# A change to a kernel

A Trainium2 kernel in raw Bass. Each change is traced through the code before it is run; then its result is given, and at the end why.

## The inputs

From the reference program:

~~~python
D_MODEL = 1024
BATCH = 1
SEQ = 256
DEPTH = 2
CHUNK = 64
N_A_LAYERS = DEPTH // 2
N_B_LAYERS = DEPTH - N_A_LAYERS
MIX_WIDTH = D_MODEL
MEM_TOKENS = 256
MEM_HEADS = 4
MEM_WIDTH = D_MODEL // 4
MEM_HEAD_DIM = MEM_WIDTH // MEM_HEADS
A_WIDTH = MIX_WIDTH - MEM_WIDTH
A_HEADS = 4
A_HEAD_DIM = A_WIDTH // A_HEADS
A_CONV = 4
B_HEAD_DIM = 64
B_HEADS = A_WIDTH // B_HEAD_DIM
B_WIDTH = B_HEADS * B_HEAD_DIM
BAND_CHUNKS = 9
BAND = BAND_CHUNKS * CHUNK
KV_PAD = BAND - CHUNK
MAX_REL = 128
REL_SIZE = MAX_REL + CHUNK
D_FF = ((8 * D_MODEL // 3 + 127) // 128) * 128
FFN_CONV = 3
A_IN = 4 * A_WIDTH + 2 * A_HEADS + MEM_WIDTH
B_IN = B_WIDTH + MEM_WIDTH
EPS = 1e-6
D_FF_2 = 2816
N_NORMS = 6
HEAD_DIM = 64
CONV_CH = 512
CONV_K = 31
SWA_HQ = 8
SWA_HKV = 2
SWA_G = SWA_HQ // SWA_HKV
WINDOW = 128
BLK = 128
FOX_H = 16
AB_IN = 2 * CONV_CH + SWA_HQ * HEAD_DIM + 2 * SWA_HKV * HEAD_DIM
AB_OUT = CONV_CH + SWA_HQ * HEAD_DIM
FOX_IN = 3 * FOX_H * HEAD_DIM + FOX_H
NEG = -1e30
def setup_inputs(seed=0):
    out = dict(first_inputs(seed))
    for name, value in second_inputs(seed + 1).items():
        if name != "x":
            out[name + "_2"] = value
    return out
def setup_inputs(seed=0):
    import zlib
    import numpy as np
    out = dict(_drawn_inputs(seed))
    spreads = {}
    factors = {'a_conv_b': 5.126, 'ffn_conv_b': 3.146, 'conv_ln_b_2': 3.628}
    for name, (base, spread) in spreads.items():
        noise = np.random.default_rng([zlib.crc32(name.encode()), seed]).standard_normal(out[name].shape)
        drawn = base * np.exp(spread * noise) if base else spread * noise
        out[name] = __import__('jax').numpy.asarray(drawn.astype(out[name].dtype))
    for name, factor in factors.items():
        out[name] = (out[name] * factor).astype(out[name].dtype)
    return out
~~~

## The kernel

This version passes the check below. Parts that the changes do not touch are left out, as marked.

~~~python
from contextlib import ExitStack
import concourse.bass as bass
from concourse import mybir
F32 = mybir.dt.float32
F32R = mybir.dt.float32r
BF16 = mybir.dt.bfloat16
ALU = mybir.AluOpType
ACT = mybir.ActivationFunctionType
AXX = mybir.AxisListType.X
P = 128
D = 1024
NCH = D // P
SEQ = 256
NTB = SEQ // P
HALF = 512
RING = 10
SLOTE = 1056
# ... lines 18 to 23 left out
A_WIDTH = 768
A_HEADS = 4
A_DH = A_WIDTH // A_HEADS
ACH = A_WIDTH // P
VA = A_DH + 1
DH = 64
B_HEADS = 12
REL = 192
CHUNK = 64
MEM_HEADS = 4
# ... lines 34 to 41 left out
CAUSAL = 3 * P
GATES = 2 * A_HEADS
# ... lines 44 to 53 stand in the diff
    GROUPS[("ffn", f)] = (FFN_AT[f], 4, 512)
def gate_slots(f, s):
    return FFN_AT[f] + 4 + 6 * (s - 1)
def down_slots(f, s):
# ... lines 58 to 74 stand in the diff
POST = 4
FINAL = EV[1]
FREED = {}
def count_releases():
    n = 0
    for name in ORDER:
# ... lines 81 to 85 left out
        if name[0] == "ffn":
            for s in range(1, STEPS):
                for part in range(2):
                    t = gate_slots(name[1], s) + 2 * part
# ... lines 90 to 100 stand in the diff
            [down_slots(name, s) + k for s in range(STEPS) for k in range(2)]
        for t in slots[:-1]:
# ... lines 103 to 112 left out
C_MIX, C_FFN, C_KV, C_FINAL, C_ACW, C_ACB, C_AHG = 0, 16, 32, 40, 48, 96, 108
C_NG2, C_LNG, C_LNB = 128, 224, 228
# ... lines 115 to 123 stand in the diff
    while left:
        n = min(left, P - at % P)
        out.append((at // P, at % P, n))
        at, left = at + n, left - n
    return out
# ... lines 129 to 139 stand in the diff
    return [(0, 256), (256, 512)] if kind.startswith("mem") else [(0, P), (P, CAUSAL)]
def build(nc, x, mem, norm_mix_g, norm_ffn_g, a_w_in, a_gate_b, a_conv_w, a_conv_b, a_head_g, a_w_out,
          kv_norm_g, w_kv, b_w_in, b_rel_bias, b_w_out, mem_w_kv, ffn_w_up, ffn_conv_w, ffn_conv_b,
# ... lines 143 to 146 left out
    with ctx:
# ... lines 148 to 152 left out
        with nc.sbuf_tensor("raw", [P, RING, SLOTE], F32) as raw:
# ... lines 154 to 156 left out
        act_parts = sb("act_parts", [P, 2, NCH, SEQ], F32R)
        with nc.sbuf_tensor("tk", [P, NTB, HALF], F32) as tk:
            pass
        hid_even = sb("hid_even", [P, 2, 2, SEQ], F32R)
        hid_odd = sb("hid_odd", [P, 2, 2, SEQ], F32R)
        rstd = sb("rstd", [P, SEQ])
        with nc.sbuf_tensor("post_g", [P, D], F32) as post_g:
            pass
        mem_out = sb("mem_out", [P, 2, MCH, SEQ], F32R)
        qk = sb("qk", [P, 16, SEQ])
# ... lines 167 to 173 left out
        ident = sb("ident", [P, P])
        mean_c = sb("mean_c", [P, P])
        turn8 = sb("turn8", [P, P])
# ... lines 177 to 196 left out
        rx = sb("rx", [P, NTB])
# ... lines 198 to 200 left out
        with nc.sbuf_tensor("rowf", [FOX_H, 2, CAUSAL], F32R) as rowf:
            pass
        misc = sb("misc", [P, 4 * CAUSAL])
        with nc.sbuf_tensor("aux", [P, B_HEADS * CAUSAL], F32) as aux:
# ... lines 205 to 214 left out
        relb = aux[:, :].rearrange("p (h k) -> p h k", h=B_HEADS)
# ... lines 216 to 226 left out
        qm = qk[:, 14:16, :]
        sqv = tk[:, :, :].rearrange("p b (c t) -> p (b c) t", c=2)
        rstd_c = qk[:, 5, :]
        def diag(j):
            if j < 16:
                return qk[:, 8 + j // 2, j % 2 * P:(j % 2 + 1) * P]
            if j < 30:
                at = (j - 16) // 7 * D + P + (j - 16) % 7 * P
# ... lines 235 to 245 left out
        def act_part(part, c, b):
            return act_parts[:, part, c, b * P:(b + 1) * P]
# ... lines 248 to 251 left out
        rstd2 = rstd[:, :].rearrange("p (a t) -> p a t", a=1).to_broadcast([P, 2, SEQ])
        def hid_whole(s, part):
            return (hid_odd if s % 2 else hid_even)[:, part, :, :]
        def hid_part(s, b, part):
            return hid_whole(s, part)[:, :, b * P:(b + 1) * P]
# ... lines 257 to 263 stand in the diff
            return 4 * NARROW if t in NARROW_SLOTS else 2 * HALF
        two = [ctx.enter_context(nc.psum_tensor(f"two{j}", [P, 1024], F32)) for j in range(4)]
        bank = [two[j // 2][:, j % 2 * 512:(j % 2 + 1) * 512] for j in range(8)]
        acc = [[bank[0], bank[1]], [bank[2], bank[3]]]
# ... lines 268 to 272 left out
        place, before = {}, {}
        for phase, ways in WAYS.items():
# ... lines 275 to 278 left out
        landed = [sem(f"landed{r}") for r in range(RING)]
        hi_done = sem("hi_done")
        lo_done = sem("lo_done")
        w_tm = sem("w_tm")
        w_dn = sem("w_dn")
        pj_full = [sem(f"pj_full{b}") for b in range(NTB)]
        pj_free = [sem(f"pj_free{b}") for b in range(NTB)]
        t_full = [sem(f"t_full{b}") for b in range(NTB)]
        t_free = [sem(f"t_free{b}") for b in range(NTB)]
        acc_full = sem("acc_full")
        xt_full = sem("xt_full")
        ah = sem("ah")
        al = sem("al")
# ... lines 292 to 294 left out
        std_x = sem("std_x")
        rx_done = sem("rx_done")
# ... lines 297 to 302 left out
        fp_full = sem("fp_full")
        fp_taken = sem("fp_taken")
        rstd_ps = sem("rstd_ps")
# ... lines 306 to 338 left out
        h_olo = sem("h_olo")
# ... lines 340 to 386 left out
        def cols(c0, c=0, n=1):
            return par[:, c0 + c:c0 + c + n]
        @block.sync
        def _(sp):
            def slot_free(t):
                if t < RING:
                    return
                kind, n = FREED[t - RING]
                sp.wait_ge({"tm": w_tm, "pj": pj_full[1], "gu": gu_full, "fp": fp_full, "dn": w_dn, "acc": acc_full}[kind], n)
            def by_rows(w):
                return w.rearrange("(k p) n -> p k n", p=P)
            def group(name, w, n0):
                a, ns, n = GROUPS[name]
                k, v = NCH // ns, by_rows(w)
                for i in range(ns):
                    slot_free(a + i)
                    sp.dma_start(raw[:, (a + i) % RING, 0:k * n].rearrange("p (k n) -> p k n", k=k),
                                 v[:, i * k:(i + 1) * k, n0:n0 + n]).then_inc(landed[(a + i) % RING], 16)
# ... lines 405 to 448 left out
            def load_relb():
                sp.wait_ge(acc_full, 4 * EV["a"] + 4)
                sp.wait_ge(tab_out, 16)
                sp.dma_start(relb[:, :, 0:P],
                             bass.AP(tensor=tab_dram.tensor, offset=P, ap=[[1, P], [512, B_HEADS], [1, P]])).then_inc(relb_in, 16)
# ... lines 454 to 463 stand in the diff
            for name, n0 in (("ABG", 512), ("ABU", 0), ("ABQ", 1024), ("ABK", 1536)):
                group(name, ab_w_in_2[0], n0)
            out_rows("swa", ab_w_out_2[0])
            def swap_keys():
                for b in range(NTB):
                    sp.wait_ge(t_free[b], TI["ABK"] + 1)
                sp.dma_start(kswap[0:64, :], qk[64:128, 4, :]).then_inc(kswap_in, 16)
                sp.dma_start(kswap[64:128, :], qk[0:64, 4, :]).then_inc(kswap_in, 16)
            swap_keys()
            ffn(3, ffn_w_gate_2[0, 1], 0, ffn_w_up_2[0, 1], 0, ffn_w_down_2[0, 1])
# ... lines 474 to 488 stand in the diff
                for half in range(2):
                    sp.wait_ge(x_upd, 4 * EV[5] + 2 * b + half + 1)
                    sp.dma_start(out[0, b * P:(b + 1) * P, half * HALF:(half + 1) * HALF],
                                 x_tok[:, b, half * HALF:(half + 1) * HALF]).then_inc(stored, 16)
            sp.wait_ge(stored, 16 * 4)
        @block.gpsimd
        def _(pool):
# ... lines 496 to 545 left out
            for h in range(A_HEADS):
                pool.wait_ge(ml_e, h + 1)
                ev = e_sb[:, h % 2, :].rearrange("p (a k) -> p a k", a=3)[:, 0:3:2, :]
                nc.gpsimd.affine_select(out=ev, in_=ev, compare_op=ALU.is_ge, fill=0.0, base=0,
# ... lines 550 to 563 stand in the diff
                    pool.wait_ge(h_max, PAIR0["swa"] + n - 1)
                for half in range(2):
                    slope = 2.0 ** (-8.0 * (2 * n + half + 1) / SWA_HQ)
                    nc.gpsimd.tensor_scalar(swab[:, n % 2, half * CAUSAL:(half + 1) * CAUSAL], dist[:, :],
                                            -slope * DH ** 0.5, None, ALU.mult).then_inc(swab_ready, 1)
# ... lines 569 to 587 left out
        def _(act):
            split = [0]
            def splits(upto):
                while split[0] <= min(upto, SLOTS - 1):
                    t = split[0]
                    act.wait_ge(landed[t % RING], LANDED[t])
                    n = slot_size(t)
                    nc.scalar.copy(w_hi[:, t % RING, 0:n], raw[:, t % RING, 0:n]).then_inc(hi_done, 1)
                    split[0] += 1
# ... lines 597 to 621 left out
            def normed_hi(key, b):
                idx, inst, ni, col = NORMS[key]
                for half in range(2):
                    act.wait_ge(xt_full, 4 * idx + 2 * b + half + 1)
                    for c in range(4 * half, 4 * half + 4):
                        nc.scalar.activation(act_part(0, c, b), acc[b][half][:, c % 4 * P:(c % 4 + 1) * P], ACT.Copy,
                                             scale=cols(col, c)).then_inc(ah, 1)
# ... lines 629 to 646 left out
            def rx_ready(key, b):
                act.wait_ge(rx_done, 2 * NORMS[key][2] + b + 1)
            def whole(name, b):
                act.wait_ge(pj_full[b], GI[name] + 1)
# ... lines 651 to 701 left out
            def to_tk(name, key, b, n=HALF, at=0):
                whole(name, b)
                rx_ready(key, b)
                return nc.scalar.activation(tk[:, b, 0:n], pj[b][:, at:at + n], ACT.Copy, scale=rx[:, b:b + 1])
            def to_values(b, at, lo, n):
                return nc.scalar.activation(vtok[:, b, at:at + n], pj[b][:, lo:lo + n], ACT.Copy, scale=rx[:, b:b + 1])
            def turned(name, dst, b, n):
                act.wait_ge(t_full[b], TI[name] + 1)
                nc.scalar.copy(dst, tb[b][:, 0:n * P].rearrange("p (k t) -> p k t", k=n)).then_inc(t_free[b], 1)
# ... lines 711 to 726 left out
            def pt_copy(phase, n):
                kind, _, _ = PAIRS[phase][n]
                g, w = PAIR0[phase] + n, width(kind)
                act.wait_ge(h_pt, g + 1)
                if g >= 2:
                    act.wait_ge(h_o, g - 1)
                nc.scalar.copy(pt_sb[:, g % 2, :].rearrange("p (a n) -> p a n", a=2)[:, :, 0:w],
                               place[g][:, :].rearrange("p (a n) -> p a n", a=2)[:, :, 0:w]).then_inc(h_ptc, 1)
            def o_hi(phase, n):
                g, (kind, _, c) = PAIR0[phase] + n, PAIRS[phase][n]
                act.wait_ge(h_o, g + 1)
                nc.scalar.copy(out_whole(kind, c, 0), place[g][:, 0:SEQ]).then_inc(h_ohi, 1)
# ... lines 739 to 816 left out
            exps("a_mem", 0)
# ... lines 818 to 824 left out
            exps("a_mem", 1)
# ... lines 826 to 873 left out
            for b in range(NTB):
                for c in range(ACH):
                    if c % 4 == 0:
                        act.wait_ge(ml_t, 2 * b + c // 4 + 1)
                    nc.scalar.activation(act_part(0, c, b), hm_turned(b, c), ACT.Copy, scale=cols(C_AHG, c)).then_inc(ml_yhi, 1)
            splits(45)
# ... lines 880 to 907 stand in the diff
            arrive(EV[1], 2, ACT.Silu)
            ffn(2, False)
# ... lines 910 to 975 left out
                exps("fox", 2 * m)
# ... lines 977 to 979 left out
                exps("fox", 2 * m + 1)
# ... lines 981 to 993 left out
        def _(dve):
            chain = [0]
            split = [0]
            def step(ins):
                chain[0] += 1
                ins.then_inc(dve_step, 1)
                dve.wait_ge(dve_step, chain[0])
            def splits(upto):
                while split[0] <= min(upto, SLOTS - 1):
                    t = split[0]
                    dve.wait_ge(hi_done, t + 1)
                    r, n = t % RING, slot_size(t)
                    nc.vector.tensor_tensor(w_lo[:, r, 0:n], raw[:, r, 0:n], w_hi[:, r, 0:n], ALU.subtract).then_inc(lo_done, 1)
                    split[0] += 1
# ... lines 1008 to 1010 left out
            def rx_ready(key, b):
                dve.wait_ge(rx_done, 2 * NORMS[key][2] + b + 1)
            def normed_lo(key, b):
                idx, inst, ni, col = NORMS[key]
                for half in range(2):
                    dve.wait_ge(ah, 16 * inst + 8 * b + 4 * half + 4)
                    for c in range(4 * half, 4 * half + 4):
                        nc.vector.scalar_tensor_tensor(out=act_part(1, c, b), in0=acc[b][half][:, c % 4 * P:(c % 4 + 1) * P],
                                                       scalar=cols(col, c), in1=act_part(0, c, b), op0=ALU.mult,
                                                       op1=ALU.subtract).then_inc(al, 1)
# ... lines 1021 to 1130 left out
            def turned(name, dst, b, at, n):
                dve.wait_ge(t_full[b], TI[name] + 1)
                return nc.vector.tensor_copy(dst[:, :, b * P:(b + 1) * P],
                                             tb[b][:, at * P:(at + n) * P].rearrange("p (k t) -> p k t", k=n))
# ... lines 1135 to 1181 left out
            def o_lo(phase, n):
                g, (kind, _, c) = PAIR0[phase] + n, PAIRS[phase][n]
                dve.wait_ge(h_ohi, g + 1)
                nc.vector.tensor_tensor(out_whole(kind, c, 1), place[g][:, 0:SEQ], out_whole(kind, c, 0), ALU.subtract).then_inc(h_olo, 1)
# ... lines 1186 to 1348 left out
            for b in range(NTB):
                for c in range(ACH):
                    if c % 4 == 0:
                        dve.wait_ge(ml_yhi, ACH * b + min(c + 4, ACH))
                    nc.vector.scalar_tensor_tensor(out=act_part(1, c, b), in0=hm_turned(b, c), scalar=cols(C_AHG, c),
                                                   in1=act_part(0, c, b), op0=ALU.mult, op1=ALU.subtract).then_inc(ml_ylo, 1)
            splits(45)
# ... lines 1356 to 1378 stand in the diff
            arrive(EV[1], 2)
            ffn(2, False)
            arrive(EV[2], "swa")
            def take_u(b):
                dve.wait_ge(pj_full[b], GI["ABU"] + 1)
# ... lines 1384 to 1387 left out
            def tap(c, j):
                src = apad[:, c, j:j + SEQ]
# ... lines 1390 to 1446 left out
            def f_sums():
                dve.wait_ge(gates_c, 2)
                nc.vector.tensor_scalar(c_sb[:, :, :], st[:, 64:64 + NTB * FOX_H].rearrange("p (b h) -> p b h", b=2), DH ** 0.5,
                                        None, ALU.mult).then_inc(gates_a, 1)
            def f_rows():
                dve.wait_ge(gates_t, 2)
                nc.vector.tensor_copy(pick[:, :], ident[0:FOX_H, 0:FOX_H])
                step(nc.vector.tensor_scalar(rowc[:, :], st[0:FOX_H, SEQ:2 * SEQ], -1.0, None, ALU.mult))
                nc.vector.tensor_copy(rowf[:, 0, 0:P], rowc[:, 0:P])
# ... lines 1456 to 1465 stand in the diff
            take_fvb(0)
            splits(430)
# ... lines 1468 to 1470 left out
            sigmoid_end(2, FOX_H, 0)
            splits(432)
# ... lines 1473 to 1481 stand in the diff
                    o_lo("fox", 2 * m - 2)
                splits(t + 6)
                scores("fox", 2 * m)
                if m:
# ... lines 1486 to 1499 stand in the diff
            arrive(EV["fox"], 5)
            ffn(5, False)
# ... lines 1502 to 1504 left out
        def _(pe):
            def mm(dst, a, w, start, stop):
                return nc.tensor.matmul(dst, a, w, start=start, stop=stop, skip_group_check=True)
            def slot_ready(t):
                pe.wait_ge(lo_done, t + 1)
            def whole_slot(t, k):
                n = slot_size(t) // k
                return [w[:, t % RING, 0:k * n].rearrange("p (k n) -> p k n", k=k) for w in (w_hi, w_lo)]
            def project(name, b):
# ... lines 1514 to 1517 left out
                for k in range(NCH):
# ... lines 1519 to 1521 left out
                    hi, lo = whole_slot(t, per)
# ... lines 1523 to 1549 left out
            def turn(name, b, n, src=None):
                pe.wait_ge(pj_free[b], GI[name] + 1)
                if TI[name]:
                    pe.wait_ge(t_free[b], TI[name])
                src = tk[:, b, :] if src is None else src
                for c in range(n):
                    ins = nc.tensor.transpose(tb[b][:, c * P:(c + 1) * P], src[:, c * P:(c + 1) * P], ident[:, :])
                ins.then_inc(t_full[b], 1)
            def turn_x(key, b):
                idx = NORMS[key][0]
                for half in range(2):
# ... lines 1561 to 1565 left out
                        pe.wait_ge(x_upd, 4 * (idx - 2) + 2 * b + half + 1)
                    for c in range(4):
# ... lines 1568 to 1579 stand in the diff
                def gate_or_up(s, part):
                    n, dst = later(f, s), gate_up(s, part)
                    if s >= 3:
                        pe.wait_ge(ff_hid if part else ff_raw, n - 2)
                    elif s == 2:
                        pe.wait_ge(t_free[part], TI[("ffn", f)] + 1)
                    else:
                        pe.wait_ge(pj_free[part], GI[("ffn", f)] + 1)
                    for i in range(2):
                        t = gate_slots(f, s) + 2 * part + i
                        slot_ready(t)
                        hi, lo = whole_slot(t, 4)
# ... lines 1592 to 1599 left out
                def down(s, b):
# ... lines 1601 to 1606 left out
                    for half in range(2):
                        for k in range(2):
                            t = down_slots(f, s) + k
                            slot_ready(t)
                            hi, lo = whole_slot(t, 2)
# ... lines 1612 to 1616 left out
                            if end:
                                ins.then_inc(acc_full, 1)
                            elif b and half:
                                ins.then_inc(w_dn, 1)
# ... lines 1621 to 1627 stand in the diff
                gate_or_up(1, 1)
                for s in range(1, LAST):
# ... lines 1630 to 1637 left out
            def out_chunk(phase, ready, i, b):
                first, order, _ = OUT[phase]
                c, t = order[i], first + i
# ... lines 1641 to 1647 stand in the diff
                    mm(acc[b][half], a_hi, hi[:, half, :], i == 0, False)
                    mm(acc[b][half], a_hi, lo[:, half, :], False, False)
                    ins = mm(acc[b][half], a_lo, hi[:, half, :], False, end)
                    if end:
                        ins.then_inc(acc_full, 1)
                if b and not end:
                    ins.then_inc(w_dn, 1)
            def project_out(phase, ready, between=None):
# ... lines 1656 to 1682 left out
            def scores(phase, n):
                kind, h0, _ = PAIRS[phase][n]
                g = PAIR0[phase] + n
                if before[g]:
                    pe.wait_ge(h_olo, before[g])
                for half in range(2):
                    h = h0 + half
                    q, k = head_qk(kind, h)
                    dst = place[g][:, half * 512:(half + 1) * 512]
                    if kind == "fox":
# ... lines 1693 to 1704 stand in the diff
                g = PAIR0[phase] + n
                pe.wait_ge(h_p, g + 1)
# ... lines 1707 to 1713 left out
            def values(phase, n):
# ... lines 1715 to 1717 left out
                for half in range(2):
                    dst = place[g][DH * half:DH * (half + 1), :]
                    pt = pt_sb[:, g % 2, half * 512:(half + 1) * 512]
                    nc.tensor.matmul(dst[:, 0:SEQ], head_v(kind, h0 + half, 0), pt[:, 0:SEQ], start=True, stop=False,
                                     skip_group_check=True)
# ... lines 1723 to 1726 left out
            def attention(phase, between=None):
# ... lines 1728 to 1742 left out
            def all_taken(name, last_turn):
                for b in range(NTB):
                    pe.wait_ge(pj_free[b], GI[name] + 1)
                    pe.wait_ge(t_free[b], TI[last_turn] + 1)
# ... lines 1747 to 1860 left out
            def a_ready(c, b):
                if c < ACH:
# ... lines 1863 to 1906 stand in the diff
                    ins = nc.tensor.matmul(bank[i][:, 0:SEQ], diag(j), apad[:, PE_CHUNKS[i], j:j + SEQ], start=j == 0,
                                           stop=j == CONV_K - 1, skip_group_check=True)
# ... lines 1909 to 1951 left out
            def swa_ready(c, b):
                if c < CCH:
                    pe.wait_ge(cv_lo, c + 1)
                else:
                    pe.wait_ge(h_olo, PAIR0["swa"] + c - CCH + 1)
# ... lines 1957 to 1959 left out
            def f_turn():
                pe.wait_ge(gates_a, 2)
# ... lines 1962 to 1991 stand in the diff
            project("FVA", 1)
            fox_part(0, 0, 0)
# ... lines 1994 to 2055 left out
~~~

## The check

Each version is built for the chip and then run in the instruction-level simulator with its race detector on. The run must end, and the outputs must be finite and agree with the reference within bounds. A version can fail by a data race, a semaphore race, a deadlock, NaN or inf, wrong values, a read of memory that it has not written, or a refusal by the build. The simulator fills memory that was never written with NaN and refuses most reads of bytes that still belong to an earlier tile.

## Change 1, to the kernel above

~~~diff
--- before.py
+++ after.py
@@ -44,10 +44,11 @@
 NARROW = 264
 GROUPS = {"M0": (0, 4, 512), "M1": (4, 4, 512), "GQ": (8, 2, NARROW), "VO0": (10, 4, 512), "VO1": (14, 4, 512),
           "QK0": (18, 4, 512), "QK1": (22, 4, 512), "QK2": (26, 4, 512), "VO2": (30, 4, 512),
-          "KV0": (108, 4, 512), "KV1": (112, 4, 512), "KV2": (116, 4, 512), "BIN0": (120, 4, 512), "BIN1": (124, 4, 512),
+          "VA": (108, 4, 512), "VB": (126, 2, 256),
           "ABG": (268, 4, 512), "ABU": (272, 4, 512), "ABQ": (276, 4, 512), "ABK": (280, 2, 256),
           "FV0": (422, 4, 512), "FVB": (426, 2, NARROW), "FVA": (428, 2, NARROW)}
 FOX_PAIRS = 430
+BAND_PARTS = {"QM": 112, "Q0": 114, "Q1": 116, "Q2": 118, "K0": 120, "K1": 122, "K2": 124}
 FFN_AT = [42, 136, 202, 290, 356, 454]
 SLOTS = 520
 for f in range(6):
@@ -58,17 +59,21 @@
     return gate_slots(f, s + 1) + 4 if s < LAST else FFN_AT[f] + 64
 def fox_slots(m, part):
     return FOX_PAIRS + 4 * m + 2 * part
-SPREAD = [0, 1, 2, 3, 4, "fox", 5]
+PARTS = {"VA": list(BAND_PARTS.items()),
+         "FVA": [(("fox", m, part), fox_slots(m, part)) for m in range(4) for part in range(2)]}
+PART_AT = dict(PARTS["VA"] + PARTS["FVA"])
+PI = {name: n for n, name in enumerate(PART_AT)}
+SPREAD = [0, "kv", 1, 2, 3, 4, "fox", 5]
 def later(f, s):
     return LAST * f + s
 NARROW_SLOTS = {a + i for a, ns, n in GROUPS.values() if n == NARROW for i in range(ns)}
 ORDER = ["M0", "M1", "GQ", "VO0", "VO1", "QK0", "QK1", "QK2", "VO2"] + [("ffn", 0)] + \
-        ["KV0", "KV1", "KV2", "BIN0", "BIN1"] + [("ffn", 1)] + [("ffn", 2)] + ["ABG", "ABU", "ABQ", "ABK"] + [("ffn", 3)] + [("ffn", 4)] + \
+        ["VA", "VB"] + [("ffn", 1)] + [("ffn", 2)] + ["ABG", "ABU", "ABQ", "ABK"] + [("ffn", 3)] + [("ffn", 4)] + \
         ["FV0", "FVB", "FVA"] + [("ffn", 5)]
 GI = {name: n for n, name in enumerate(ORDER)}
 TI = {name: n for n, name in enumerate(g for g in ORDER if g not in
-                                       ("VO0", "VO1", "VO2", "KV2", "ABG", "FVB", "FVA", "FV0"))}
-OUT = {"a": (34, [6, 7, 0, 1, 2, 3, 4, 5], 2), "band": (128, [0, 1, 2, 3, 4, 5, 6, 7], 4),
+                                       ("VO0", "VO1", "VO2", "VA", "VB", "ABG", "FVB", "FVA", "FV0"))}
+OUT = {"a": (34, [6, 7, 0, 1, 2, 3, 4, 5], 2), "band": (128, [6, 7, 0, 1, 2, 3, 4, 5], 4),
        "swa": (282, [4, 5, 6, 7, 0, 1, 2, 3], 4), "fox": (446, [0, 1, 2, 3, 4, 5, 6, 7], 4)}
 EVENTS = ["a", 0, "band", 1, 2, "swa", 3, 4, "fox", 5]
 EV = {name: n for n, name in enumerate(EVENTS)}
@@ -90,11 +95,10 @@
                     n += 1
                     FREED[t] = ("tm", n)
                     FREED[t + 1] = ("gu", 2 * later(name[1], s) - 1 + part)
-        if name == "FVA":
-            for i in range(8):
-                n += 1
-                FREED[FOX_PAIRS + 2 * i] = ("tm", n)
-                FREED[FOX_PAIRS + 2 * i + 1] = ("fp", i + 1)
+        for part, t in PARTS.get(name, []):
+            n += 1
+            FREED[t] = ("tm", n)
+            FREED[t + 1] = ("fp", PI[part] + 1)
     n = 0
     for e, name in enumerate(EVENTS):
         slots = [OUT[name][0] + i for i in range(NCH)] if name in OUT else \
@@ -115,9 +119,9 @@
 C_FCW = [256, 384]
 C_FCB = [256 + 66, 384 + 66]
 C_CW, C_CB = 512, 636
-NORMS = {"a": (1, 1, 0, C_MIX), 0: (2, 2, 1, C_FFN), "kv": (3, 3, 2, C_KV), "band": (3, 4, 2, C_MIX + 8),
-         1: (4, 5, 3, C_FFN + 8), 2: (5, 6, 5, C_NG2), "swa": (6, 7, 6, C_NG2 + 16), 3: (7, 8, 7, C_NG2 + 32),
-         4: (8, 9, 8, C_NG2 + 48), "fox": (9, 10, 9, C_NG2 + 64), 5: (10, 11, 10, C_NG2 + 80)}
+NORMS = {"a": (1, 1, 0, C_MIX), 0: (2, 2, 1, C_FFN), "kv": (3, 3, 2, C_KV), "band": (3, 4, 2, C_MIX + 8), "kv2": (3, 5, 2, C_KV),
+         1: (4, 6, 3, C_FFN + 8), 2: (5, 7, 5, C_NG2), "swa": (6, 8, 6, C_NG2 + 16), 3: (7, 9, 7, C_NG2 + 32),
+         4: (8, 10, 8, C_NG2 + 48), "fox": (9, 11, 9, C_NG2 + 64), 5: (10, 12, 10, C_NG2 + 80)}
 N_FINAL = 4
 def a_head_rows(h):
     at, left, out = h * A_DH, A_DH, []
@@ -129,11 +133,11 @@
 def pairs(kind, heads, chunk):
     return [(kind, 2 * j, chunk + j) for j in range(heads // 2)]
 PAIRS = {"a_mem": pairs("mem0", MEM_HEADS, 6),
-         "band": pairs("band", B_HEADS, 0) + pairs("mem1", MEM_HEADS, 6),
+         "band": pairs("mem1", MEM_HEADS, 6) + pairs("band", B_HEADS, 0),
          "swa": pairs("swa", SWA_HQ, 4),
          "fox": pairs("fox", FOX_H, 0)}
 PAIR0 = {"a_mem": 0, "band": 2, "swa": 10, "fox": 14}
-WAYS = {"a_mem": (0, 0), "band": (0, 1, 2, 3) * 2, "swa": (1, 2, 3, 1), "fox": (0, 1, 3, 0, 1, 3, 2, 3)}
+WAYS = {"a_mem": (0, 0), "band": (3, 3, 0, 1, 3, 1, 2, 3), "swa": (1, 2, 3, 1), "fox": (0, 1, 3, 0, 1, 3, 2, 3)}
 def width(kind):
     return 512 if kind.startswith("mem") else CAUSAL
 def cuts(kind):
@@ -257,7 +261,9 @@
         def out_whole(kind, c, part):
             if kind == "fox" and c < 4:
                 return fox_parts[:, part, c, :]
-            if kind == "mem0":
+            if kind == "band" and c < 2:
+                return hid_odd[:, part, c, :]
+            if kind.startswith("mem"):
                 return mem_out[:, part, c - ACH, :]
             return act_parts[:, part, c, :]
         def slot_size(t):
@@ -454,10 +460,19 @@
                 sp.dma_start(relb[:, :, P:CAUSAL],
                              bass.AP(tensor=tab_dram.tensor, offset=0, ap=[[1, P], [512, B_HEADS], [1, 2 * P]])).then_inc(relb_in, 16)
             ffn(0, ffn_w_up[0], DFF, ffn_w_up[0], 0, ffn_w_down[0], {4: load_relb})
+            def part_rows(name, w, n0):
+                for i in range(2):
+                    t = PART_AT[name] + i
+                    slot_free(t)
+                    sp.dma_start(raw[:, t % RING, 0:2 * HALF].rearrange("p (k n) -> p k n", k=4),
+                                 by_rows(w)[:, 4 * i:4 * i + 4, n0:n0 + SEQ]).then_inc(landed[t % RING], 16)
+            group("VA", w_kv, A_WIDTH)
+            part_rows("QM", b_w_in[0], A_WIDTH)
             for j in range(3):
-                group(f"KV{j}", w_kv, j * HALF)
-            for j in range(2):
-                group(f"BIN{j}", b_w_in[0], j * HALF)
+                part_rows(f"Q{j}", b_w_in[0], j * SEQ)
+            for j in range(3):
+                part_rows(f"K{j}", w_kv, j * SEQ)
+            group("VB", w_kv, A_WIDTH + HALF)
             out_rows("band", b_w_out[0])
             ffn(1, ffn_w_up[1], DFF, ffn_w_up[1], 0, ffn_w_down[1])
             ffn(2, ffn_w_gate_2[0, 0], 0, ffn_w_up_2[0, 0], 0, ffn_w_down_2[0, 0])
@@ -474,15 +489,9 @@
             ffn(4, ffn_w_gate_2[1, 0], 0, ffn_w_up_2[1, 0], 0, ffn_w_down_2[1, 0])
             for name, n0 in (("FV0", 2048), ("FVB", 2824), ("FVA", 2560)):
                 group(name, fox_w_in_2[0], n0)
-            fv = by_rows(fox_w_in_2[0])
             for m in range(4):
                 for part in range(2):
-                    for i in range(2):
-                        t = fox_slots(m, part) + i
-                        n0 = part * D + m * SEQ
-                        slot_free(t)
-                        sp.dma_start(raw[:, t % RING, 0:2 * HALF].rearrange("p (k n) -> p k n", k=4),
-                                     fv[:, 4 * i:4 * i + 4, n0:n0 + SEQ]).then_inc(landed[t % RING], 16)
+                    part_rows(("fox", m, part), fox_w_in_2[0], part * D + m * SEQ)
             out_rows("fox", fox_w_out_2[0])
             ffn(5, ffn_w_gate_2[1, 1], 0, ffn_w_up_2[1, 1], 0, ffn_w_down_2[1, 1])
             for b in range(NTB):
@@ -550,14 +559,13 @@
                                         pattern=[[0, 2], [1, P]], channel_multiplier=-1).then_inc(ml_mask, 1)
             def gain_row(vec):
                 pool.dma_start(post_g[:, :], spread(vec, D)).then_inc(gain_in, 16)
-            pool.wait_ge(acc_full, 4 * EV["a"] + 4)
-            gain_row(final_g)
             pool.wait_ge(relb_in, 32)
             for half in (0, 2):
                 v = relb[CHUNK:P, :, half * P + CHUNK:(half + 1) * P]
                 ins = nc.gpsimd.memset(v, NEG)
             ins.then_inc(vec_const, 1)
             pool.wait_ge(acc_full, 4 * EV["band"] + 4)
+            gain_row(final_g)
             nc.gpsimd.memset(apad[:, :, 0:CONV_K - 1], 0.0).then_inc(vec_const, 1)
             def alibi(n):
                 if n >= 2:
@@ -880,28 +888,77 @@
             arrive(EV["a"], 0, ACT.Silu)
             ffn(0, True)
             arrive(EV[0], "kv", None)
-            def take_kv(j, b):
-                name = f"KV{j}"
-                if j == 0:
-                    ins = to_tk(name, "kv", b)
-                elif j == 1:
-                    to_tk(name, "kv", b, SEQ)
-                    ins = to_values(b, 0, SEQ, SEQ)
-                else:
-                    whole(name, b)
-                    ins = to_values(b, SEQ, 0, HALF)
-                ins.then_inc(pj_free[b], 1)
-            for j in range(3):
+            def take_v(name, b, at, n):
+                whole(name, b)
+                rx_ready("kv", b)
+                to_values(b, at, 0, n).then_inc(pj_free[b], 1)
+            def hi_chunk(key, c, b):
+                nc.scalar.activation(act_part(0, c, b), acc[b][c // 4][:, c % 4 * P:(c % 4 + 1) * P], ACT.Copy,
+                                     scale=cols(NORMS[key][3], c)).then_inc(ah, 1)
+            def band_hi(b):
+                if b == 0:
+                    whole("VA", 0)
+                for c in range(NCH):
+                    if b and c % 4 == 0:
+                        act.wait_ge(al, 16 * NORMS["kv"][1] + 8 * b + c + 4)
+                    if b and c % 2 == 0:
+                        act.wait_ge(w_tm, FREED[108 + c // 2][1]) if c < 6 else whole("VA", 1)
+                    hi_chunk("band", c, b)
+            def keys_hi(half):
+                act.wait_ge(fp_full, PI["Q2"] + 1) if half else act.wait_ge(w_tm, FREED[PART_AT["Q2"]][1])
                 for b in range(NTB):
-                    take_kv(j, b)
-                    if j == 2:
-                        normed_hi("band", b)
-                    splits(GROUPS[f"KV{j}"][0] + 9 + 2 * b)
-            for j in range(2):
-                for b in range(NTB):
-                    to_tk(f"BIN{j}", "band", b).then_inc(pj_free[b], 1)
-                    splits(GROUPS[f"BIN{j}"][0] + 9 + 2 * b)
-            attention("band", lambda n: splits(137) if n == 1 else None)
+                    for c in range(4 * half, 4 * half + 4):
+                        hi_chunk("kv2", c, b)
+            take_v("VA", 0, 0, HALF)
+            band_hi(0)
+            splits(115)
+            band_hi(1)
+            take_v("VA", 1, 0, HALF)
+            splits(117)
+            exps("band", 0)
+            splits(119)
+            pt_copy("band", 0)
+            o_hi("band", 0)
+            splits(120)
+            keys_hi(0)
+            splits(121)
+            keys_hi(1)
+            splits(122)
+            exps("band", 1)
+            splits(123)
+            pt_copy("band", 1)
+            splits(124)
+            exps("band", 2)
+            o_hi("band", 1)
+            splits(125)
+            exps("band", 3)
+            splits(126)
+            pt_copy("band", 2)
+            exps("band", 4)
+            splits(127)
+            pt_copy("band", 3)
+            o_hi("band", 2)
+            splits(128)
+            take_v("VB", 0, HALF, SEQ)
+            pt_copy("band", 4)
+            o_hi("band", 3)
+            splits(129)
+            take_v("VB", 1, HALF, SEQ)
+            exps("band", 5)
+            o_hi("band", 4)
+            splits(130)
+            exps("band", 6)
+            splits(131)
+            pt_copy("band", 5)
+            splits(132)
+            o_hi("band", 5)
+            pt_copy("band", 6)
+            exps("band", 7)
+            splits(133)
+            o_hi("band", 6)
+            pt_copy("band", 7)
+            splits(135)
+            o_hi("band", 7)
             splits(141)
             arrive(EV["band"], 1, ACT.Silu)
             ffn(1, True)
@@ -1356,23 +1413,79 @@
             arrive(EV["a"], 0)
             ffn(0, True)
             arrive(EV[0], "kv")
-            for j in range(2):
-                splits(115 + 4 * j)
+            def lo_chunk(key, c, b):
+                nc.vector.scalar_tensor_tensor(out=act_part(1, c, b), in0=acc[b][c // 4][:, c % 4 * P:(c % 4 + 1) * P],
+                                               scalar=cols(NORMS[key][3], c), in1=act_part(0, c, b), op0=ALU.mult,
+                                               op1=ALU.subtract).then_inc(al, 1)
+            def band_lo(b):
+                for c in range(NCH):
+                    if c % 4 == 0:
+                        dve.wait_ge(ah, 16 * NORMS["band"][1] + 8 * b + c + 4)
+                    lo_chunk("band", c, b)
+            def keys_lo(half):
                 for b in range(NTB):
-                    splits(GROUPS[f"KV{j}"][0] + 9 + 2 * b)
-                    turned(f"KV{j}", qk[:, 6:10, :] if j == 0 else qk[:, 10:12, :], b, 0, 4 - 2 * j).then_inc(t_free[b], 1)
-            normed_lo("band", 0)
+                    dve.wait_ge(ah, 16 * NORMS["kv2"][1] + 8 * half + 4 * b + 4)
+                    for c in range(4 * half, 4 * half + 4):
+                        lo_chunk("kv2", c, b)
+            def take_part(name, src, dst):
+                dve.wait_ge(fp_full, PI[name] + 1)
+                nc.vector.tensor_tensor(dst, src.rearrange("p (k t) -> p k t", k=2), rstd2, ALU.mult).then_inc(fp_taken, 1)
+            band_lo(0)
+            splits(115)
+            band_lo(1)
+            dve.wait_ge(rstd_ps, SPREAD.index("kv") + 1)
+            step(nc.vector.tensor_copy(rstd[:, :], bank[6][:, 0:SEQ]))
+            splits(116)
+            take_part("QM", bank[7], qm)
+            splits(117)
+            scores("band", 0)
+            splits(118)
+            take_part("Q0", bank[4], qk[:, 0:2, :])
+            probs("band", 0)
+            splits(119)
+            take_part("Q1", bank[5], qk[:, 2:4, :])
+            o_lo("band", 0)
+            splits(120)
+            keys_lo(0)
+            scores("band", 1)
+            splits(121)
+            keys_lo(1)
+            take_part("Q2", bank[4], qk[:, 4:6, :])
+            splits(122)
+            probs("band", 1)
+            splits(123)
+            take_part("K0", bank[5], qk[:, 6:8, :])
+            splits(124)
+            scores("band", 2)
+            o_lo("band", 1)
             splits(125)
-            normed_lo("band", 1)
+            take_part("K1", bank[4], qk[:, 8:10, :])
+            scores("band", 3)
+            probs("band", 2)
+            splits(126)
+            scores("band", 4)
+            probs("band", 3)
+            splits(127)
+            take_part("K2", bank[5], qk[:, 10:12, :])
+            o_lo("band", 2)
+            probs("band", 4)
+            splits(128)
+            o_lo("band", 3)
             splits(129)
-            for b in range(NTB):
-                turned("BIN0", qk[:, 0:4, :], b, 0, 4).then_inc(t_free[b], 1)
-                splits(131 + 2 * b)
-            for b in range(NTB):
-                turned("BIN1", qk[:, 4:6, :], b, 0, 2)
-                turned("BIN1", qm, b, 2, 2).then_inc(t_free[b], 1)
+            scores("band", 5)
+            o_lo("band", 4)
+            splits(130)
+            scores("band", 6)
+            probs("band", 5)
+            splits(132)
+            probs("band", 6)
+            o_lo("band", 5)
+            scores("band", 7)
+            splits(133)
+            probs("band", 7)
+            o_lo("band", 6)
             splits(135)
-            attention("band", lambda n: splits(137) if n == 1 else None)
+            o_lo("band", 7)
             splits(141)
             arrive(EV["band"], 1)
             ffn(1, True)
@@ -1456,10 +1569,8 @@
                 step(nc.vector.tensor_copy(rowf[:, 0, P:CAUSAL], rowc[:, :]))
                 nc.vector.tensor_tensor(rowf[:, 1, 0:P], rowc[:, 0:P], rowf[:, 0, 0:P], ALU.subtract)
                 nc.vector.tensor_tensor(rowf[:, 1, P:CAUSAL], rowc[:, :], rowf[:, 0, P:CAUSAL], ALU.subtract).then_inc(gates_m, 1)
-            def take_part(m, part):
-                dve.wait_ge(fp_full, 2 * m + part + 1)
-                nc.vector.tensor_tensor(qk[:, 8 * part + 2 * m:8 * part + 2 * m + 2, :],
-                                        bank[4 + part].rearrange("p (k t) -> p k t", k=2), rstd2, ALU.mult).then_inc(fp_taken, 1)
+            def take_pair(m, part):
+                take_part(("fox", m, part), bank[4 + part], qk[:, 8 * part + 2 * m:8 * part + 2 * m + 2, :])
             dve.wait_ge(rstd_ps, SPREAD.index("fox") + 1)
             step(nc.vector.tensor_copy(rstd[:, :], acc[0][0][:, 0:SEQ]))
             splits(429)
@@ -1473,9 +1584,9 @@
             f_sums()
             splits(433)
             f_rows()
-            take_part(0, 0)
+            take_pair(0, 0)
             splits(435)
-            take_part(0, 1)
+            take_pair(0, 1)
             for m in range(4):
                 t = fox_slots(m, 0)
                 if m:
@@ -1486,14 +1597,14 @@
                     o_lo("fox", 2 * m - 1)
                 splits(t + 7)
                 if m < 3:
-                    take_part(m + 1, 0)
+                    take_pair(m + 1, 0)
                 scores("fox", 2 * m + 1)
                 splits(t + 8)
                 probs("fox", 2 * m)
                 probs("fox", 2 * m + 1)
                 splits(t + 9)
                 if m < 3:
-                    take_part(m + 1, 1)
+                    take_pair(m + 1, 1)
             o_lo("fox", 6)
             o_lo("fox", 7)
             splits(459)
@@ -1568,12 +1679,27 @@
                         ins = nc.tensor.transpose(acc[b][half][:, c * P:(c + 1) * P],
                                                   x_tok[:, b, (4 * half + c) * P:(4 * half + c + 1) * P], ident[:, :])
                     ins.then_inc(xt_full, 1)
-            def spread_rstd(key):
+            def spread_rstd(key, dst):
                 for b in range(NTB):
                     pe.wait_ge(rx_done, 2 * NORMS[key][2] + b + 1)
-                    ins = nc.tensor.matmul(acc[0][0][:, b * P:(b + 1) * P], rx[:, b:b + 1].to_broadcast([P, P]), ident[:, :],
+                    ins = nc.tensor.matmul(dst[:, b * P:(b + 1) * P], rx[:, b:b + 1].to_broadcast([P, P]), ident[:, :],
                                            start=True, stop=True, skip_group_check=True)
                 ins.then_inc(rstd_ps, 1)
+            def part(name, dst, i, normed=None):
+                t = PART_AT[name] + i
+                slot_ready(t)
+                hi, lo = whole_slot(t, 4)
+                for k in range(4):
+                    c = 4 * i + k
+                    if normed:
+                        pe.wait_ge(ah, normed(c))
+                        pe.wait_ge(al, normed(c))
+                    for j in range(2):
+                        d, w = dst[:, j * SEQ:(j + 1) * SEQ], slice(j * P, (j + 1) * P)
+                        mm(d, hi[:, k, w], act_parts[:, 0, c, :], c == 0 and j == 0, False)
+                        mm(d, hi[:, k, w], act_parts[:, 1, c, :], False, False)
+                        ins = mm(d, lo[:, k, w], act_parts[:, 0, c, :], False, c == NCH - 1)
+                ins.then_inc(fp_full if i else w_tm, 1)
             def ffn(f, conv):
                 def turn_hid(b):
                     turn(("ffn", f), b, 4 if conv else 2, gu_t[b] if conv else hid_t[b])
@@ -1621,7 +1747,7 @@
                 turn_x(f, 0)
                 first_project(("ffn", f), 0, f, lambda: turn_x(f, 1))
                 first_project(("ffn", f), 1, f)
-                spread_rstd(f)
+                spread_rstd(f, acc[0][0])
                 turn_hid(0)
                 gate_or_up(1, 0)
                 turn_hid(1)
@@ -1641,7 +1767,7 @@
                 slot_ready(t)
                 ready(c, b)
                 hi, lo = whole_slot(t, 2)
-                kind = "mem0" if phase == "a" and c >= ACH else phase
+                kind = "mem" if phase in ("a", "band") and c >= ACH else phase
                 a_hi, a_lo = (out_whole(kind, c, part)[:, b * P:(b + 1) * P] for part in range(2))
                 end = i == NCH - 1
                 for half in range(2):
@@ -1693,12 +1819,11 @@
                         for part in range(2):
                             nc.tensor.matmul(dst[:, 0:CAUSAL], pick[:, h:h + 1].to_broadcast([FOX_H, P]), rowf[:, part, :],
                                              start=part == 0, stop=False, skip_group_check=True)
+                    if kind == "band":
+                        nc.tensor.matmul(dst[:, 0:CAUSAL], turn8[:, :], relb[:, h, :], start=True, stop=False, skip_group_check=True)
                     for b, (lo, hi) in enumerate(cuts(kind)):
-                        ins = nc.tensor.matmul(dst[:, lo:hi], q[:, b * P:(b + 1) * P], k[:, 0:hi - lo], start=kind != "fox",
-                                               stop=kind != "band", skip_group_check=True)
-                        if kind == "band":
-                            ins = nc.tensor.matmul(dst[:, lo:hi], turn8[:, :], relb[:, h, lo:hi], start=False, stop=True,
-                                                   skip_group_check=True)
+                        ins = nc.tensor.matmul(dst[:, lo:hi], q[:, b * P:(b + 1) * P], k[:, 0:hi - lo],
+                                               start=kind not in ("fox", "band"), stop=True, skip_group_check=True)
                 ins.then_inc(h_s, 1)
             def turns(phase, n):
                 kind, _, _ = PAIRS[phase][n]
@@ -1863,44 +1988,89 @@
                     pe.wait_ge(ml_ylo, ACH * b + c + 1)
             project_out("a", a_ready, {2: turn_heads})
             ffn(0, True)
+            def band_normed(c):
+                return 16 * NORMS["band"][1] + NCH + c + 1
+            def keys_normed(c):
+                return 16 * NORMS["kv2"][1] + 8 * (c // 4) + 4 + c % 4 + 1
+            def band_part(name, dst, i):
+                if i == 0 and name in ("Q2", "K0", "K1", "K2"):
+                    pe.wait_ge(fp_taken, PI[name] - 1)
+                part(name, dst, i, {"QM": band_normed, "K0": keys_normed}.get(name))
+            def band_out(i, b):
+                if i == 0:
+                    pe.wait_ge(h_olo, PAIR0["band"] + (6 if b else 3))
+                out_chunk("band", lambda c, b: pe.wait_ge(h_olo, PAIR0["band"] + (c - 6 if c >= 6 else c + 2) + 1), i, b)
             turn_x("kv", 0)
-            first_project("KV0", 0, "kv", lambda: turn_x("kv", 1))
-            first_project("KV0", 1, "kv")
-            turn("KV0", 0, 4)
-            project("KV1", 0)
-            turn("KV0", 1, 4)
-            project("KV1", 1)
-            turn("KV1", 0, 2)
-            project("KV2", 0)
-            turn("KV1", 1, 2)
-            project("KV2", 1)
-            first_project("BIN0", 0, "band")
-            first_project("BIN0", 1, "band")
-            turn("BIN0", 0, 4)
-            project("BIN1", 0)
-            turn("BIN0", 1, 4)
-            project("BIN1", 1)
-            turn("BIN1", 0, 4)
-            turn("BIN1", 1, 4)
-            all_taken("BIN1", "BIN1")
+            first_project("VA", 0, "kv", lambda: turn_x("kv", 1))
+            first_project("VA", 1, "kv")
+            spread_rstd("kv", bank[6])
+            band_part("QM", bank[7], 0)
+            band_part("QM", bank[7], 1)
+            pe.wait_ge(pj_free[0], GI["VA"] + 1)
+            band_part("Q0", bank[4], 0)
+            pe.wait_ge(fp_taken, PI["QM"] + 1)
+            scores("band", 0)
+            band_part("Q0", bank[4], 1)
+            pe.wait_ge(pj_free[1], GI["VA"] + 1)
+            band_part("Q1", bank[5], 0)
+            turns("band", 0)
+            band_part("Q1", bank[5], 1)
+            values("band", 0)
+            band_part("Q2", bank[4], 0)
+            band_part("Q2", bank[4], 1)
+            scores("band", 1)
+            band_part("K0", bank[5], 0)
+            band_part("K0", bank[5], 1)
+            turns("band", 1)
+            band_part("K1", bank[4], 0)
+            values("band", 1)
             pe.wait_ge(vec_const, 1)
-            def last_of_pairs(phase, n):
-                return lambda: [stage(phase, n + k) for k, stage in ((1, turns), (0, values)) if n + k < len(PAIRS[phase])]
-            def attention_start(phase):
-                last = len(PAIRS[phase])
-                for n in range(last):
-                    scores(phase, n)
-                    if n >= 1:
-                        turns(phase, n - 1)
-                    if n >= 2:
-                        values(phase, n - 2)
+            pe.wait_ge(fp_taken, PI["K0"] + 1)
+            scores("band", 2)
+            band_part("K1", bank[4], 1)
+            scores("band", 3)
+            band_part("K2", bank[5], 0)
+            turns("band", 2)
+            pe.wait_ge(fp_taken, PI["K1"] + 1)
+            scores("band", 4)
+            band_part("K2", bank[5], 1)
+            turns("band", 3)
+            values("band", 2)
+            project("VB", 0)
+            turns("band", 4)
+            values("band", 3)
+            pe.wait_ge(fp_taken, PI["K2"] + 1)
+            project("VB", 1)
+            scores("band", 5)
+            values("band", 4)
+            band_out(0, 0)
+            band_out(1, 0)
+            for b in range(NTB):
+                pe.wait_ge(pj_free[b], GI["VB"] + 1)
+            scores("band", 6)
+            band_out(2, 0)
+            band_out(3, 0)
+            turns("band", 5)
+            band_out(4, 0)
+            values("band", 5)
+            scores("band", 7)
+            turns("band", 6)
+            band_out(0, 1)
+            band_out(1, 1)
+            band_out(2, 1)
+            values("band", 6)
+            turns("band", 7)
+            band_out(3, 1)
+            band_out(5, 0)
+            values("band", 7)
+            band_out(6, 0)
+            band_out(7, 0)
+            for i in range(4, NCH):
+                band_out(i, 1)
+            ffn(1, True)
+            ffn(2, False)
             def pair_ready(phase, first):
                 return lambda c, b: pe.wait_ge(h_olo, PAIR0[phase] + c - first + 1)
-            attention_start("band")
-            pe.wait_ge(h_olo, PAIR0["band"] + 6)
-            project_out("band", pair_ready("band", 0), {1: last_of_pairs("band", 6), 3: last_of_pairs("band", 7)})
-            ffn(1, True)
-            ffn(2, False)
             def conv_taps(i, lo, hi):
                 for j in range(lo, hi):
                     pe.wait_ge(diags, CONV_K * i + j + 1)
@@ -1962,30 +2132,22 @@
                 for b in range(NTB):
                     ins = nc.tensor.transpose(st[0:FOX_H, SEQ + b * P:SEQ + (b + 1) * P], c_sb[:, b, :], ident[:, :])
                 ins.then_inc(gates_t, 1)
-            def fox_part(m, part, i):
-                dst, t = bank[4 + part], fox_slots(m, part) + i
+            def fox_part(m, which, i):
+                name = ("fox", m, which)
                 if i == 0 and m:
-                    pe.wait_ge(fp_taken, 2 * m + part - 1)
+                    pe.wait_ge(fp_taken, PI[name] - 1)
                 if i == 0 and m == 0:
-                    pe.wait_ge(pj_free[part], GI["FVA"] + 1)
-                slot_ready(t)
-                hi, lo = whole_slot(t, 4)
-                for k in range(4):
-                    for j in range(2):
-                        c, d, w = 4 * i + k, dst[:, j * SEQ:(j + 1) * SEQ], slice(j * P, (j + 1) * P)
-                        mm(d, hi[:, k, w], act_parts[:, 0, c, :], c == 0 and j == 0, False)
-                        mm(d, hi[:, k, w], act_parts[:, 1, c, :], False, False)
-                        ins = mm(d, lo[:, k, w], act_parts[:, 0, c, :], False, c == NCH - 1)
-                ins.then_inc(fp_full if i else w_tm, 1)
+                    pe.wait_ge(pj_free[which], GI["FVA"] + 1)
+                part(name, bank[4 + which], i)
             def fox_scores(n):
-                pe.wait_ge(fp_taken, 2 * (n // 2) + 2)
+                pe.wait_ge(fp_taken, PI[("fox", n // 2, 1)] + 1)
                 scores("fox", n)
             def fox_out(i, b):
                 out_chunk("fox", pair_ready("fox", 0), i, b)
             turn_x("fox", 0)
             first_project("FV0", 0, "fox", lambda: turn_x("fox", 1))
             first_project("FV0", 1, "fox")
-            spread_rstd("fox")
+            spread_rstd("fox", acc[0][0])
             project("FVB", 0)
             project("FVB", 1)
             project("FVA", 0)
~~~

### Trace

1. Hunks in order.
   - The tables replace KV0-2 and BIN0-1 with VA (108-111), seven parts of two slots (112-125) and VB (126-127). PI runs QM 0, Q0 1, Q1 2, Q2 3, K0 4, K1 5, K2 6, fox 7-14. SPREAD gains "kv", and TI drops VA and VB.
   - OUT["band"] starts with chunks 6 and 7. FREED covers PARTS.
   - NORMS gains "kv2" as instance 5. The mem1 pairs come first, and WAYS is new.
   - out_whole sends band chunks 0-1 to hid_odd and all mem to mem_out.
   - SP loads via part_rows. Pool moves gain_row.
   - The ACT, DVE and PE band schedules are handwritten. The scores bias matmul moves first. Fox uses the shared part and take_part.

2. Weights and columns. VA takes w_kv from 768, width 512, and VB from 1280, width 256, so all 768 value columns are covered. K0-K2 take 0, 256 and 512. Q0-Q2 and QM take b_w_in columns 0 to 1023. A part slot holds 4*256 = 1024 elements, and slot_size gives 2*HALF = 1024. `hi[:, k, w]` is 128 columns wide, so dst holds 128 features by 256 tokens, twice: one full bank. Shapes agree.

3. Slot release counts. VA, the seven parts and VB stand in FREED in that order, and PE issues VA, QM to K2 and then VB in the same order, so "tm" counts stay monotone. "fp" is PI+1: 1 to 7 here and 8 to 15 for fox. Fox take-over waits use PI-1; for ("fox",1,0), PI = 9 gives 8, so ("fox",0,0) is taken. This agrees with the old 2m+part-1 plus 7.

4. Does rewriting act_parts overtake the VA projection? `if b == 0: whole("VA", 0)` guards token half 0. For half 1, `act.wait_ge(w_tm, FREED[108 + c // 2][1])` waits for the slot holding chunks c and c+1, and chunks 6-7 use whole("VA", 1). DVE follows ah, so its low parts inherit the guard. The wait `al, 16 * NORMS["kv"][1] + 8 * b + c + 4` gives 60 and 64: DVE has left acc[1][0] and acc[1][1] before ACT reads them again, so no two-engine access meets in one bank. The DVE low chunks start after four ACT chunks, when ACT is in the next bank.

5. The kv2 rewrite. keys_hi(0) waits for Q2's first slot to be released (chunks 0-3 read), keys_hi(1) for fp_full 4. Counts: half, then b, then c gives 80+8*half+4*b+4, and keys_normed(c) = 80+8*(c//4)+4+c%4+1 names the b=1 chunk. For c=0 that is 85 and for c=7 it is 96. Both match the order issued. Later norms moved up by one, from 6 to 12, as 16 more increments of ah and al require.

6. PSUM banks. spread_rstd("kv") uses bank 6 and QM bank 7. scores("band",0) in banks 6-7 waits fp_taken 1, and DVE's rstd copy precedes that take. Q0/Q2/K1 use bank 4 and Q1/K0/K2 bank 5; Q2, K0, K1 and K2 wait for 2, 3, 4 and 5 taken, which frees the earlier tenant. Pair 2 takes banks 0-1 after fp_taken 5; K0's take comes after keys_lo(1) on DVE, so the last acc readers are done. Pair 3 takes banks 2-3 likewise. VB(0) follows fp_taken 6 and VB(1) follows 7. Pair 6 takes banks 4-5 after both pj_free waits. Output b=0 waits for PAIR0+3 (pair 2), b=1 for PAIR0+6 (pair 5, the last tenant of banks 2-3). Those are the right counts.

7. Operands of pairs. Pairs 2 and 3 need K0, 4 and 5 need K1, 6 and 7 need K2; the waits 5, 6 and 7 precede scores 2, 4 and 6. VA covers heads 0-7, pairs 2-5, and its pj_free waits precede any band values; VB's waits precede values 6.

8. Do head outputs overwrite inputs still in use? Pairs 2 and 3 finish while VB still reads act_parts; out_whole puts them in hid_odd. Pair 4 writes act_parts chunk 2, and ACT issues o_hi("band",4) after take_v("VB",1), whose pj_full[1] count follows both VB projections. The reader maps band c<2 to hid_odd and c>=6 through kind "mem" to mem_out.

9. gain_row. The `with ... post_g: pass` releases 4096 bytes just before mem_out of 2*2*256*4 = 4096 bytes, so they appear to share an address. Now mem1 writes mem_out, and the gain load waits `acc_full, 4 * EV["band"] + 4`. The move is therefore needed, and is sufficient. relb's memset keeps relb_in 32, which already implies the out-projection wait removed before it.

10. Bias first. The turn8 matmul has start=True over 384 columns in one bank; the two q-k matmuls add with start=False. By the Trainium skill's PSUM page, bits set by the first make the later ones accumulate. The mem kinds still start per cut in disjoint columns, and each cut is one matmul with start and stop, so no bit is cleared that a later matmul needs.

11. Deadlock, early. DVE's old splits(115) came before KV0; now band_lo(0) comes first and depends on VA slots 108-111. Does DVE split these earlier? The ffn and arrive bodies are left out. The printed fox start waits rstd_ps directly before splits(429), after PE consumed 422-425, just past ffn(4), which points to the same reach past ffn(0). Then QM needs 112-113, given by splits(115) on both engines.

12. Deadlock, middle. ACT splits(119) needs 108 and 109 freed, done in VA(1). DVE takes Q0, then probs 0, which lets PE turn 0; Q1's second half follows, with slot 117 split. keys_hi(1) needs Q2 whole, slots 118-119, split. DVE scores 2 needs PE scores 2, which needs K0 taken, earlier on DVE. ACT exps 2 then o_hi 1, and DVE o_lo 1 after scores 2: no circle. scores 4 in banks 6-7 needs o_lo 1, issued before.

13. Deadlock, tail. DVE splits(132) blocks on ACT's 132, behind pt_copy 5, behind PE turns 5, behind band_out(3,0), which needs slot 131. The loop finishes 131 before waiting on 132, and ACT split 131 after exps 6; probs 5 stands before. It proceeds. PE scores 7 needs o_lo 4; pt_copy 6 needs turns 6 after scores 7, whose probs 6 came earlier on DVE. turns 7 needs probs 7, after exps 7; values 7 needs band_out(5,0), slot 133, given by both. Slots 134-135 follow K2's release. PE issues b=0 and b=1 in chunk order, so w_dn stays in order.

14. Two-deep buffers. exps n always follows pt_copy n-2 on ACT, and DVE scores n follows probs n-2, so nothing seen overtakes. The removed attention_start and last_of_pairs have no printed remaining user; the swa calls are left out.

15. Weighing: no printed line shows a fault. The riskiest new access is pair 4's write into act_parts while VB reads it, closed by take_v("VB",1) before o_hi 4. The remaining doubt is in the unseen split depth and helper bodies. The forecast is a pass.

Verdict before the run: it passes the check (chance of passing: 82 in 100).

### Result

The version passed the check. It also gave the right result on a Trainium2 chip.

## Why change 1 passed

A near version failed with a data race:

~~~text
RaceCondition: Single-core race (core 0)
READ(rx) without proper synchronization with prior op WRITE(rx) which is DVE instruction #394, but this READ is only synchronized with DVE instructions through #393.
Prior Instruction I-4448 : DVE Reciprocal wait:S[std_x]>=5 out=[dt.float32@rx_set:[[2, 128], [1, 1]]] in=[dt.float32@ssx_set:[[2, 128], [1, 1]]]  update:S[rx_done]++1
Current Instruction I-1911 : ACT Activation wait:S[pj_full0]>=11 out=[dt.float32@vals_set:[[2048, 128], [1, 512]]] in=[dt.float32@two2_set:[[1024, 128], [1, 512]], 0, dt.float32@rx_set:[[2, 128], [1, 1]], 0] func=ActivationFunctionType.Copy  update:S[pj_free0]++1
~~~

From that version to this one (the hunks that bear on the fault; 7 others are left out):

~~~diff
--- before.py
+++ after.py
@@ -891,4 +891,5 @@
             def take_v(name, b, at, n):
                 whole(name, b)
+                rx_ready("kv", b)
                 to_values(b, at, 0, n).then_inc(pj_free[b], 1)
             def hi_chunk(key, c, b):
~~~

The place where the near version broke is `take_v`, a new reader of `rx` on ACT. It scales a projection with `scale=rx[:, b:b + 1]`, and DVE writes `rx`. For VA, `whole(name, b)` proves that PE finished, not that DVE's reciprocal of `rx` did: the projection's operands come from `act_parts`, which `cols(...)` scales and `rx` does not. So PE can finish VA without DVE's reciprocal being ordered before ACT's read.

The near version lacked `rx_ready("kv", b)`, and its message names the pair. `pj_full0>=11` is GI["VA"] + 1 = 10 + 1, hence `take_v("VA", 0, ...)`. `std_x>=5` fits norm index 2, half 0: 2*2 + 0 + 1, and `rx_done` reaches 5 with that reciprocal. ACT was synchronized through DVE instruction #393, the write is #394.

The added line waits `rx_done` to 5 for b=0 and 6 for b=1. The deciding rule, from the message, is that a read must be ordered after the write it uses.

In the earlier kernel `take_kv` called `to_tk` for KV0 first, and `to_tk` holds `rx_ready(key, b)`; the later `to_values` reads on ACT came after it. The rewrite removed that path. PE's `spread_rstd("kv", bank[6])` does wait on `rx_done`, but only after both VA projections, so it cannot cover this read. The near version on a chip: not run.

The trace in hindsight. The forecast was right. But the cause shown by the near run was missed: no step mentions `rx_ready` or asks who orders `rx` before `take_v`. Step 7 checks VA's `pj_free` waits and step 8 uses `take_v("VB",1)`, neither its scale operand; step 15 names pair 4's write as riskiest. Step 4 did close a real ordering, with `al` at 60 and 64 recounted right. Step 11 rested on the left-out `ffn` and `arrive` bodies by likeness to fox, step 14 left the swa calls open and step 9 said only "appear to share an address". The pass settles, for the simulator, that the deadlock and split-depth doubts did not occur; the chip result is a separate run.

To carry over. When a rewrite replaces a helper that waited for a per-token scale, check that each new reader of that scale is ordered after its write: the projection's completion does not cover a write that PE itself was not ordered after.
